# A change to a kernel

A Trainium2 kernel in Tile for eight cores. Each change is traced through the code before it is run; then its result is given, and at the end why.

## The inputs

From the reference program:

~~~python
D_MODEL = 1024
BATCH = 1
SEQ = 128
DEPTH = 1
DEC_BATCH = 1
DEC_SEQ = 1024
PAST_LEN = 128
GRID_W = 64
D_FOURIER = 512
N_FOURIER_GROUPS = 8
FOURIER_GROUP = D_FOURIER // N_FOURIER_GROUPS
D_RWKV = D_MODEL - D_FOURIER
HEAD_SIZE = 64
N_RWKV_HEADS = D_RWKV // HEAD_SIZE
DECAY_LORA = 64
ICLR_LORA = 64
GATE_LORA = 128
D_RWKV_IN = 3 * D_RWKV + 2 * DECAY_LORA + 2 * ICLR_LORA + GATE_LORA
D_IN = D_FOURIER + D_RWKV_IN
D_FF = 2816
N_MOD = 9
RMS_EPS = 1e-6
GN_EPS = 64e-5
kernel_name = 'hybrid_fnet_rwkv7_diffusion_step'
_drawn_inputs = setup_float32
def setup_float32(seed: int = 0) -> dict:
    key = jax.random.key(0)
    ks = jax.random.split(key, 32)
    f32 = jnp.float32
    def nrm(k, shape, s):
        return jax.random.normal(k, shape, f32) * s
    def unif(k, shape, lo, hi):
        return jax.random.uniform(k, shape, f32, lo, hi)
    L = DEPTH
    st_shape = (DEC_BATCH, DEPTH, N_RWKV_HEADS, HEAD_SIZE, HEAD_SIZE)
    return {
        'x_prompt': nrm(ks[0], (BATCH, SEQ, D_MODEL), 1.0),
        'x_sample': nrm(ks[1], (DEC_BATCH, DEC_SEQ, D_MODEL), 1.0),
        'state_fwd': nrm(ks[2], st_shape, 0.5),
        'state_bwd': nrm(ks[3], st_shape, 0.5),
        'c': nrm(ks[4], (DEC_BATCH, D_MODEL), 1.0),
        'c_ctx': nrm(ks[5], (D_MODEL,), 1.0),
        'w_mod': nrm(ks[6], (L, D_MODEL, N_MOD * D_MODEL), 0.5 * D_MODEL ** -0.5),
        'b_mod': nrm(ks[7], (L, N_MOD * D_MODEL), 0.02),
        'norm_g': 1.0 + nrm(ks[8], (L, 3, D_MODEL), 0.05),
        'ffn_w_gate': nrm(ks[9], (L, 2, D_MODEL, D_FF), D_MODEL ** -0.5),
        'ffn_w_up': nrm(ks[10], (L, 2, D_MODEL, D_FF), D_MODEL ** -0.5),
        'ffn_w_down': nrm(ks[11], (L, 2, D_FF, D_MODEL), D_FF ** -0.5),
        'w_in': nrm(ks[12], (L, D_MODEL, D_IN), D_MODEL ** -0.5),
        'shift_mu': unif(ks[13], (L, D_RWKV_IN), 0.2, 0.8),
        'decay_w0': unif(ks[14], (L, 2, D_RWKV), -6.0, -1.0),
        'decay_w2': nrm(ks[15], (L, 2, DECAY_LORA, D_RWKV), 0.5 * DECAY_LORA ** -0.5),
        'iclr_a0': nrm(ks[16], (L, 2, D_RWKV), 0.1),
        'iclr_a2': nrm(ks[17], (L, 2, ICLR_LORA, D_RWKV), 0.5 * ICLR_LORA ** -0.5),
        'gate_g2': nrm(ks[18], (L, GATE_LORA, D_RWKV), GATE_LORA ** -0.5),
        'k_k': 0.85 + nrm(ks[19], (L, D_RWKV), 0.05),
        'k_a': 1.0 + nrm(ks[20], (L, D_RWKV), 0.05),
        'r_k': nrm(ks[21], (L, D_RWKV), 0.1),
        'ln_x_w': 1.0 + nrm(ks[22], (L, D_RWKV), 0.05),
        'ln_x_b': nrm(ks[23], (L, D_RWKV), 0.02),
        'w_out': nrm(ks[24], (L, D_MODEL, D_MODEL), D_MODEL ** -0.5),
        'final_norm': 1.0 + nrm(ks[25], (D_MODEL,), 0.05),
    }
def setup_float32(seed=0):
    import zlib
    import numpy as np
    out = dict(_drawn_inputs(seed))
    spreads = {}
    factors = {'state_fwd': 8.0, 'state_bwd': 8.0, 'ln_x_w': 8.0, 'ln_x_b': 34.479}
    for name, (base, spread) in spreads.items():
        noise = np.random.default_rng([zlib.crc32(name.encode()), seed]).standard_normal(out[name].shape)
        drawn = base * np.exp(spread * noise) if base else spread * noise
        out[name] = jnp.asarray(drawn.astype(out[name].dtype))
    for name, factor in factors.items():
        out[name] = (out[name] * factor).astype(out[name].dtype)
    return out
def setup_inputs():
    return {k: jnp.asarray(v).astype(jnp.bfloat16) for k, v in setup_float32(0).items()}
~~~

## The kernel

This version passes the check below. Parts that the changes do not touch are left out, as marked.

~~~python
import math
import ml_dtypes
import numpy as np
import concourse.bass as bass
from concourse import mybir
from concourse.kernels.custom_comms.mesh import (
    tile_mesh_allgather_device,
    tile_mesh_alltoall_device,
)
_MESH = ("core_a", "core_b", "hbm")
_ALL = [list(range(8))]
ACT = mybir.ActivationFunctionType
ALU = mybir.AluOpType
BF = mybir.dt.bfloat16
F32 = mybir.dt.float32
LAM = math.exp(-0.5)
ND = 1024
NFF = 2816
NM = 22
NRING = 19
def input_shard_spec():
    last2 = (None, _MESH)
    return {
        "x_prompt": (None, _MESH, None),
# ... lines 25 to 32 stand in the diff
        "iclr_a2": (None, None, None, _MESH),
        "gate_g2": (None, None, _MESH),
        "k_k": last2,
        "k_a": last2,
        "r_k": last2,
        "ln_x_w": last2,
        "ln_x_b": last2,
    }
def _consts():
    eye = np.eye(128, dtype=np.float32)
    e64 = np.eye(64, dtype=np.float32)
    z64 = np.zeros((64, 64), np.float32)
    e2 = np.block([[e64, e64], [e64, e64]])
    blk = np.kron(np.eye(2, dtype=np.float32), np.ones((64, 64), np.float32))
    ones = np.full((128, 128), 1.0 / ND, np.float32)
# ... lines 48 to 55 left out
    scan = np.ones((128, 18, 66), np.float32)
    scan[:, :, 0] = 0.0
    cls = f(np.arange(128)[:, None] % 4 == np.arange(4)[None, :])
    parts = [eye, ones, e2, cls, blk, maskx, maskz, i64, -i64, scan.reshape(128, -1)]
    names = ["eye", "ones", "e2", "cls", "blk", "maskx", "maskz", "i64", "ni64", "scan"]
# ... lines 61 to 86 left out
def bc(ap, axis, n):
    a = ap.unsqueeze(axis)
    shape = list(a.shape)
    shape[axis] = n
    return a.to_broadcast(shape)
def kernel(tc, ins, outs):
# ... lines 93 to 97 left out
    from contextlib import ExitStack
    es = ExitStack()
    with es:
        per = es.enter_context(tc.sbuf_pool(name="per", bufs=1))
        ring = es.enter_context(tc.sbuf_pool(name="ring", bufs=NRING))
        tmp = es.enter_context(tc.sbuf_pool(name="tmp", bufs=3))
        pp = es.enter_context(tc.psum_pool(name="pp", bufs=1))
        def sb(shape, dt, name):
            return per.tile(shape, dt, name=name)
        def ps(shape, dt=F32, tag="mm", bufs=4):
            return pp.tile(shape, dt, name=tag, tag=tag, bufs=bufs)
        flip = [0]
        def cp(out, in_, eng=None):
            if eng is None:
                flip[0] ^= 1
                eng = "v" if flip[0] else "s"
            if eng == "v":
                nc.vector.tensor_copy(out, in_)
            elif eng == "s":
                nc.scalar.copy(out, in_)
            else:
                nc.gpsimd.tensor_copy(out, in_)
# ... lines 120 to 126 stand in the diff
            o, w = offs[n]
            return cm[:, o : o + w]
        eye = C_("eye")
        x_in = sb([128, ND], BF, "x_in")
        xp_big = sb([72, ND], BF, "xp_in")
# ... lines 132 to 145 stand in the diff
            dma(out=out, in_=in_)
            if small:
                small.pop(0)()
        def wtile(gate=None):
            w = ring.tile([128, 4096], BF, name="w")
            if gate is not None:
                nc.vector.tensor_copy(
                    w[0:1, :].rearrange("p (q x) -> p q x", q=16)[:, :, 0], bc(gate, 1, 16)
                )
            return w
        def load_cols(src, c0, n, gate=None):
            w = wtile(gate)
            wv = w[:].rearrange("p (k c) -> p k c", k=8)
            s = src.rearrange("(k p) c -> p k c", p=128)
            for h in range(4):
                wdma(
                    out=wv[:, 2 * h : 2 * h + 2, 0:n],
# ... lines 163 to 169 stand in the diff
        nc.gpsimd.memset(a2bd[:], 0.0)
        g2 = sb([128, 64], BF, "g2")
        lnw = sb([128, 64], BF, "lnw")
        lnb = sb([128, 64], BF, "lnb")
        st_in = sb([128, 64], BF, "st_in")
        dft = sb([128, 9, 2, 128], BF, "dft")
        def later(out, in_):
            small.append(lambda: dma(out=out, in_=in_))
        def pair_row(r, a):
# ... lines 179 to 228 stand in the diff
            )
        xT = sb([128, 8, 144], F32, "xT")
        for hf in range(2):
            tp = ps([128, 4, 144], BF)
            for q in range(4):
                k = hf * 4 + q
                nc.tensor.transpose(
                    tp[:, q, 0:128], x_in[:, k * 128 : k * 128 + 128], eye[:]
                )
                nc.tensor.transpose(
# ... lines 239 to 245 stand in the diff
            q = tmp.tile(shape, F32, name=nm + "q", bufs=2)
            nc.vector.tensor_scalar(
                out=y[:].bitcast(I32), in0=x.bitcast(I32), scalar1=-0.5, scalar2=1597463007.0, op0=ALU.mult, op1=ALU.add
            )
            for _ in range(2):
                nc.vector.tensor_tensor(out=q[:], in0=y[:], in1=y[:], op=ALU.mult)
                nc.vector.scalar_tensor_tensor(out=q[:], in0=x, scalar=-0.5, in1=q[:], op0=ALU.mult, op1=ALU.mult)
# ... lines 253 to 287 stand in the diff
            for a, b, s in pieces:
# ... lines 289 to 295 stand in the diff
                )
        def ffn_load(f, gate):
            gs, us, ds = [], [], [None] * 4
            s = ins["ffn_w_down"][0, f].rearrange("(k p) c -> p k c", p=128)
            def down(ks, pairs):
                w = wtile(gate[0])
                out = []
                for j, pr in enumerate(pairs):
                    nk = 16 if ks == 0 else 6
                    wv = w[:, j * 1536 : j * 1536 + nk * 256].rearrange("p (k c) -> p k c", c=256)
                    for h in range(0, nk, 4):
                        e = min(nk, h + 4)
                        wdma(out=wv[:, h:e, :], in_=s[:, ks + h : ks + e, pr * 256 : pr * 256 + 256])
                    out.append(wv)
                return out
            def go():
                for b in range(6):
                    n = 512 if b < 5 else 256
                    for lst, nm in ((gs, "ffn_w_gate"), (us, "ffn_w_up")):
                        g = None if f == 0 and b == 0 and not us and not gs[1:] and nm == "ffn_w_gate" else gate[0]
                        lst.append(load_cols(ins[nm][0, f], 512 * b, n, g))
                        yield
                    if stream_after and b == 1:
                        small.extend(stream_after.pop())
                for p in (0, 2):
                    (lo,) = down(0, [p])
                    yield
                    h0, h1_ = down(16, [p, p + 1])
                    yield
                    (l1,) = down(0, [p + 1])
                    ds[p], ds[p + 1] = (lo, h0), (l1, h1_)
                    yield
            return (gs, us, ds), go()
        def take(gen, n=99):
            for _ in range(n):
                if next(gen, gen) is gen:
                    break
        FULL = [(0, 144, 0)]
        def ffn_up(h, w):
            gs, us, ds = w
            act = tmp.tile([128, NM, 144], BF, name="act", bufs=1)
            split = 3
            gus = [ps([128, 2, 144]) for _ in range(split)]
            def mms(gu, m, a, b):
                for j, wt in enumerate((gs, us)):
                    for k in range(8):
                        mm(
                            gu[:, j, a:b],
                            wt[m // 4][:, k, (m % 4) * 128 : (m % 4) * 128 + 128],
                            h[:, k, a:b],
                            start=(k == 0),
                            stop=(k == 7),
                        )
            def post(gu, m):
                sg = tmp.tile([128, 144], BF, name="sg")
                nc.scalar.activation(sg[:], gu[:, 0, :], ACT.Silu)
                nc.vector.tensor_tensor(out=act[:, m, :], in0=gu[:, 1, :], in1=sg[:], op=ALU.mult)
            for a, b, _ in HALF:
                for m in range(split):
                    mms(gus[m], m, a, b)
                    if a:
                        post(gus[m], m)
            for m in range(split, NM):
                gu = ps([128, 2, 144])
                mms(gu, m, 0, 144)
                post(gu, m)
            return act
        def down_mms(acc, act, ds, m, a, b):
            lo, hi_ = ds[m // 2]
            for k in range(NM):
                wv, kk_ = (lo, k) if k < 16 else (hi_, k - 16)
                mm(
                    acc[:, 0 : b - a],
                    wv[:, kk_, (m % 2) * 128 : (m % 2) * 128 + 128],
                    act[:, k, a:b],
                    start=(k == 0),
# ... lines 372 to 378 stand in the diff
        pair_row(1, ins["iclr_a0"][0:1])
        for q, nm in enumerate(("k_k", "k_a", "r_k")):
            pair_row(2 + q, twice(ins[nm][0:1]))
        for q in range(3):
# ... lines 383 to 388 stand in the diff
            later(a2bd[h, h], ins["iclr_a2"][0, d])
        later(g2[:], ins["gate_g2"][0])
        later(lnw[:], ins["ln_x_w"][0].partition_broadcast(128))
# ... lines 392 to 412 stand in the diff
        nc.vector.tensor_copy(smu[:], VT[:, 62:65])
        nc.vector.tensor_scalar(
            out=smu[0:64, :], in0=VT[0:64, 62:65], scalar1=-1.0, scalar2=1.0, op0=ALU.mult, op1=ALU.add
        )
        sml = sb([128, 3, 7], F32, "sml")
        for q in range(3):
            col = VT[:, 65 + q : 66 + q]
            nc.vector.tensor_scalar(
                out=sml[:, q, 0:1], in0=col, scalar1=-1.0, scalar2=1.0, op0=ALU.mult, op1=ALU.add
            )
            nc.vector.tensor_scalar(out=sml[:, q, 1:5], in0=C_("cls"), scalar1=col, scalar2=None, op0=ALU.mult)
            nc.vector.tensor_tensor(out=sml[:, q, 5:7], in0=sml[:, q, 1:3], in1=sml[:, q, 3:5], op=ALU.add)
            for j in range(7):
                nc.vector.tensor_scalar(
                    out=Dm[:, q, j, :], in0=eye, scalar1=sml[:, q, j : j + 1], scalar2=None, op0=ALU.mult
                )
        for q in range(3):
            nc.vector.tensor_scalar(
                out=Dx[:, q, :], in0=C_("e2"), scalar1=smu[:, q : q + 1], scalar2=None, op0=ALU.mult
            )
        Db = sb([64, 3, 4, 128], BF, "Db")
        smx = sb([64, 3, 4], F32, "smx")
        for q in range(3):
            col = VT[0:64, 62 + q : 63 + q]
            nc.vector.tensor_scalar(
                out=smx[:, q, 0:2], in0=C_("cls")[0:64, 2:4], scalar1=col, scalar2=None, op0=ALU.mult
            )
            nc.vector.scalar_tensor_tensor(
                out=smx[:, q, 2:4], in0=C_("cls")[0:64, 0:2], scalar=col, in1=smx[:, q, 0:2], op0=ALU.mult, op1=ALU.add
            )
            for j in range(4):
                nc.vector.tensor_scalar(
                    out=Db[:, q, j, :], in0=C_("e2")[0:64], scalar1=smx[:, q, j : j + 1], scalar2=None, op0=ALU.mult
                )
        vsc = sb([128, 5], F32, "vsc")
        nc.vector.tensor_scalar(
            out=vsc[:, 0:1], in0=VT[:, 60:61], scalar1=-0.5, scalar2=1.0, op0=ALU.mult, op1=ALU.add
        )
        nc.vector.tensor_scalar(out=vsc[:, 1:2], in0=VT[:, 59:60], scalar1=1024.0, scalar2=None, op0=ALU.mult)
        nc.vector.tensor_scalar(out=vsc[:, 2:4], in0=VT[:, 57:59], scalar1=0.5, scalar2=None, op0=ALU.mult)
        nc.vector.tensor_scalar(out=vsc[:, 4:5], in0=VT[:, 60:61], scalar1=0.5, scalar2=None, op0=ALU.mult)
        g2h = sb([128, 2, 64], BF, "g2h")
        nc.vector.tensor_scalar(out=g2h[:, 0, :], in0=g2[:], scalar1=0.5, scalar2=None, op0=ALU.mult)
# ... lines 456 to 478 stand in the diff
            ap = t[:, o : o + n]
            return ap.rearrange(pat, **kw) if pat else ap
        ch = lambda t, o: sub(t, o, 1152, "p (c x) -> p c x", x=64)
        ch2 = lambda t, o: sub(t, o, 2304, "p (c a x) -> p c a x", a=2, x=64)
        ch3 = lambda t, o: sub(t, o, 3456, "p (c a x) -> p c a x", a=3, x=64)
# ... lines 484 to 513 left out
        hs = slice(64, 128)
# ... lines 515 to 517 left out
        nc.gpsimd.tensor_copy(Bc[:, :, 1, :], bc(C_("ni64"), 1, 18))
        nc.gpsimd.tensor_copy(AR[:, :, 2, :], bc(C_("i64"), 1, 18))
# ... lines 520 to 527 left out
        def shift(X):
            flat = X.rearrange("p r a t -> p (r a t)")
            seg = X.rearrange("p r a t -> p (r a) t")
            def mv(j, step, d, s_, eng):
                eng(out=d[64 + j : 128 : step], in_=s_[j:64:step])
            q0, q1 = nc.sync.dma_start, nc.gpsimd.dma_start
            mv(0, 4, flat[:, 1:3528], flat[:, 0:3527], q0)
            mv(1, 4, flat[:, 0:3527], flat[:, 1:3528], q0)
            mv(2, 4, seg[:, :, 65:129], seg[:, :, 0:64], q0)
            mv(3, 4, seg[:, :, 0:64], seg[:, :, 65:129], q0)
# ... lines 538 to 544 stand in the diff
        cp(sL, pl[:], "v")
        fl = lambda t: t.rearrange("p r a t -> p r (a t)")
        tile_mesh_allgather_device(
            tc, fl(rL), sL.rearrange("p a t -> p (a t)"), "R p f -> S p R f", replica_groups=_ALL
        )
        for i in range(4):
            pr = ps([128, 3, 144])
            for j, w in enumerate((wr, wk, wv_)):
                for k in range(8):
                    mm(pr[:, j, :], w[:, k, i * 128 : i * 128 + 128], h2[:, k, :], start=(k == 0), stop=(k == 7))
            for e in range(2):
                hs = slice(64 * e, 64 * e + 64)
                eng = "v" if e == 0 else "s"
                cp(
# ... lines 559 to 562 left out
                cp(sX[0:64, 2 * i + e, :, 130:146], pr[hs, :, 128:144], eng)
        tile_mesh_alltoall_device(tc, fl(RX[0:64]), fl(sX[0:64]), replica_groups=_ALL)
        shift(RX)
        for i in range(0, 4, 2):
            pr = ps([128, 2, 144])
            for j in range(2):
                for k in range(8):
                    mm(pr[:, j, :], wu[:, k, (i + j) * 128 : (i + j) * 128 + 128], h2[:, k, :], start=(k == 0), stop=(k == 7))
            for e in range(2):
                cp(
# ... lines 573 to 576 left out
        tile_mesh_alltoall_device(tc, rU[0:64], sU[0:64], replica_groups=_ALL)
        gate = RX[64:65, 7, 2, 144:145]
        for hf in range(2):
            nc.vector.tensor_copy(v8[hf][0:1, 0:2049:2048], bc(gate, 1, 2))
            for q in range(2):
                dma(
# ... lines 583 to 585 left out
        nc.vector.tensor_copy(dft[0:1, 0, 0, 0:1], gate)
        dma(out=dft[:].rearrange("p a b c -> p (a b c)"), in_=cdft_d[:, :])
        w_out_t = []
        for hh in range(2):
            w = wtile(gate)
            nc.vector.tensor_copy(
                w[64:65, :].rearrange("p (q x) -> p q x", q=16)[:, :, 0], bc(gate, 1, 16)
            )
            wv2 = w[:].rearrange("p (k c) -> p k c", k=4)
            src = ins["w_out"][0].rearrange("(two r p) c -> two p r c", two=2, p=64)
            for e in range(2):
                for r in range(0, 4, 2):
                    dma(out=wv2[64 * e : 64 * e + 64, r : r + 2, :], in_=src[e, :, 4 * hh + r : 4 * hh + r + 2, :])
            w_out_t.append(wv2)
# ... lines 600 to 605 stand in the diff
            D = [Dm[:, a, j, :] for j in range(7)]
            src = lambda r0, r1, x0, x1: rL[:, r0:r1, a, x0:x1]
            kw = dict(start=False, stop=True, skip_group_check=True)
            for g in range(2):
                P = ps([128, 512], tag=tags[g], bufs=NB[tags[g]])
                Pv = P[:].rearrange("p (r q x) -> p r q x", r=4, q=2)
                R = 4 * g
                mm(P[:].rearrange("p (r t) -> p r t", r=4), D[0], src(R, R + 4, 0, 128), start=True, stop=True)
                s4 = src(R, R + 4, 0, 128).rearrange("p r (q x) -> p r q x", q=2)
                mm(Pv[:, :, :, 1:64], D[1], s4[:, :, :, 0:63], **kw)
                mm(Pv[:, :, :, 0:63], D[2], s4[:, :, :, 1:64], **kw)
                mm(Pv[:, :, 1, :], D[3], src(R, R + 4, 0, 64), **kw)
                lo = 1 if g == 0 else 0
                mm(Pv[:, lo:4, 0, :], D[3], src(R + lo - 1, R + 3, 64, 128), **kw)
                mm(Pv[:, :, 0, :], D[4], src(R, R + 4, 64, 128), **kw)
                hi = 3 if g == 1 else 4
                mm(Pv[:, 0:hi, 1, :], D[4], src(R + 1, R + 1 + hi, 0, 64), **kw)
                yield g, P[:]
            P = ps([128, 128], tag=tags[2], bufs=NB[tags[2]])
            Pv = P[:].rearrange("p (r x) -> p r x", r=8)
            mm(Pv, D[0], src(0, 8, 128, 144), start=True, stop=True)
            mm(Pv[:, :, 1:16], D[5], src(0, 8, 128, 143), **kw)
            mm(Pv[:, 1:8, 0:1], D[5], src(0, 7, 143, 144), **kw)
            mm(Pv[:, :, 0:15], D[6], src(0, 8, 129, 144), **kw)
            mm(Pv[:, 0:7, 15:16], D[6], src(1, 8, 128, 129), **kw)
            yield 2, P[:]
        def mixX(a):
            low = slice(0, 64)
            D = [Db[low, a, j, :] for j in range(4)]
            src = lambda r0, r1, x0, x1: RX[low, r0:r1, a, x0:x1]
            kw = dict(start=False, stop=True, skip_group_check=True)
            for g in range(2):
                P = ps([128, 512])
                Pv = P[:].rearrange("p (r q x) -> p r q x", r=4, q=2)
# ... lines 640 to 642 left out
                mm(Pv[:, lo:4, 0, :], D[0], src(R + lo - 1, R + 3, 65, 129), **kw)
                hi = 3 if g == 1 else 4
                mm(Pv[:, 0:hi, 1, :], D[1], src(R + 1, R + 1 + hi, 0, 64), **kw)
                yield g, P[:]
            P = ps([128, 128])
            Pv = P[:].rearrange("p (r x) -> p r x", r=8)
            mm(P[:], Dx[:, a, :], RX[:, :, a, 130:146], start=True, stop=True)
            mm(Pv[:, 1:8, 0:1], D[2], src(0, 7, 145, 146), **kw)
            mm(Pv[:, 0:7, 15:16], D[3], src(1, 8, 130, 131), **kw)
            yield 2, P[:]
        CG = [(0, 8), (8, 16), (16, 18)]
        HS = [slice(0, 64), slice(64, 128)]
        tt = nc.vector.tensor_tensor
        ET = mybir.EngineType
        def w_mm(g):
# ... lines 658 to 660 left out
            nc.scalar.activation(kdT[:, t0:t1], P[:, 0 : t1 - t0], ACT.Tanh, bias=vsc[:, 2:3], scale=0.5)
# ... lines 662 to 703 left out
        def products(g, P):
            (t0, t1), (c0, c1) = GC[g], CG[g]
            sl = slice(t0, t1)
# ... lines 707 to 715 left out
        order.enter_context(tc.manual_schedule(engines={ET.PE}))
        with tc.manual_schedule(engines={ET.Activation, ET.DVE}):
# ... lines 718 to 765 left out
        for (c0, c1), (t0, t1) in zip(CG, GC):
# ... lines 767 to 772 left out
        for c0 in range(0, 18, 2):
# ... lines 774 to 779 left out
        for c0 in range(0, 18, 4):
# ... lines 781 to 814 left out
        def tr(src, I=I64):
# ... lines 816 to 848 left out
        for c0, c1 in G3:
# ... lines 850 to 909 left out
        for _ in rest:
            pass
        for c0 in [0, 12, 4, 8, 16]:
# ... lines 913 to 926 left out
        for c0 in [0, 12, 4, 8, 16]:
# ... lines 928 to 947 left out
        for _ in per_chunk(nfn, lambda a, b, P: cp(NN[:, a:b], P, "s")):
# ... lines 949 to 987 left out
        chf = pp.tile([128, 8, 64], F32, name="chf")
        chb = pp.tile([128, 8, 64], F32, name="chb")
        yps = pp.tile([128, 8, 64], F32, name="yps")
# ... lines 991 to 1015 left out
        def y_part(R, o, final, first=True):
# ... lines 1017 to 1024 left out
        def y_out(Rs, src):
# ... lines 1026 to 1049 left out
            for p in range(0, n, 2):
# ... lines 1051 to 1058 left out
                if m == 2:
                    a, b = Rs[p : p + 2]
                    cp(sM[64:128, a : b + 1 : b - a, 0:128], tp[64:128], "v" if p else "s")
                else:
                    cp(sM[64:128, :, 128:144], tp[64:128, 0, :].rearrange("p (r x) -> p r x", r=8), "s")
# ... lines 1064 to 1068 left out
        def prompt_end():
            P = ps([64, 128], BF)
            nc.tensor.transpose(P[:], fin[:], eye)
            fst = sb([64, 128], BF, "fst")
            cp(fst[:], P[:], "v")
            fsa = sb([64, 8, 128], BF, "fsa")
            tile_mesh_allgather_device(tc, fsa[:], fst[:], "R p f -> S p R f", replica_groups=_ALL)
            for d in range(2):
                dma(
# ... lines 1078 to 1080 left out
        for i in range(15):
            step(i, 15 - i, False)
            next(four, 0)
            if i == 1:
                step(16, 17, False)
                for R in (3, 4, 2, 5, 1, 6, 0, 7):
                    y_part(R, yps[:, R, :], False, R == 3)
# ... lines 1088 to 1091 left out
            if i == 4:
                prompt_end()
                nc.scalar.activation(dum[:, 0:1], fin[0:1, 0:1], ACT.Silu)
            if i == 5:
                fill.append(y_out([8], [yp8[:]]))
            if i in (9, 11, 13):
                Rs = {9: (3, 4), 11: (2, 5), 13: (1, 6)}[i]
                for R in Rs:
                    y_part(R, yps[:, R, :], True)
                if i < 13:
                    fill.append(y_out(Rs, [yps[:, R, :] for R in Rs]))
            for _ in range(2):
                if fill and next(fill[0], fill) is fill:
                    fill.pop(0)
        for R in (0, 7):
            y_part(R, yps[:, R, :], True)
        for g in fill:
            take(g)
        Rs = (1, 6, 0, 7)
        take(y_out(Rs, [yps[:, R, :] for R in Rs]))
        take(four)
        take(gen2, 3)
        order.close()
        tile_mesh_alltoall_device(tc, rM, sM, replica_groups=_ALL)
        gate2[0] = rM[0:1, 0, 0:1]
        take(gen2)
        h3 = h_tile()
        for hi, (a, b, pieces) in enumerate(HALF):
            for m in range(8):
                acc = ps([128, 72])
                for r in range(8):
                    mm(
                        acc[:],
                        w_out_t[r // 4][:, r % 4, m * 128 : m * 128 + 128],
                        rM[:, r, a:b],
                        start=(r == 0),
# ... lines 1128 to 1134 stand in the diff
            ms = ms[0:72, 0, 0:1]
            op = ps([72, 1024], BF, tag="yps" if hi else "fo", bufs=1)
            t = tmp.tile([128, 8, 72], BF, name="t", bufs=2)
            sqs = []
            def finish(m):
                nc.tensor.transpose(op[:, m * 128 : m * 128 + 128], t[:, m, :], eye[:])
                mm(ms, sqs[m][:], C_("ones")[:, 0:1], start=(m == 0), stop=(m == 7))
            for m in range(8):
                acc = ps([128, 72])
                down_mms(acc, act, w2[2], m, a, b)
                resid_add(m, acc, 2, pieces, a)
                nc.scalar.activation(t[:, m, :], xT[:, m, a:b], ACT.Copy, scale=VT[:, 49 + m : 50 + m])
                sq = tmp.tile([128, 72], BF, name="sqf", bufs=4)
                nc.scalar.square(sq[:], xT[:, m, a:b])
                sqs.append(sq)
# ... lines 1150 to 1153 left out
            me = tmp.tile([72, 2], F32, name="mef", bufs=2)
            nc.vector.tensor_scalar(out=me[:, 0:1], in0=ms, scalar1=1e-6, scalar2=None, op0=ALU.add)
            rs = rsqrt(me[:, 0:1], [72, 1], "fn")
            yS = x_in if hi == 0 else xp_big
            nc.vector.tensor_scalar(out=yS[0:72, 0:512], in0=op[:, 0:512], scalar1=rs[:, 0:1], scalar2=None, op0=ALU.mult)
            nc.scalar.activation(yS[0:72, 512:1024], op[:, 512:1024], ACT.Copy, scale=rs[:, 0:1])
            ys = outs[1][0].rearrange("(r p) c -> p r c", p=128)
            for hf in range(2):
                sl = slice(512 * hf, 512 * hf + 512)
                g = wtile()[0:72, :].rearrange("p (r c) -> p r c", r=8)
                tile_mesh_allgather_device(tc, g, yS[0:72, sl], "R p f -> S p R f", replica_groups=_ALL)
                if hi == 0:
                    dma(out=ys[0:72, :, sl], in_=g)
                else:
                    dma(out=ys[72:128, :, sl], in_=g[0:56])
                    dma(out=outs[0][0].rearrange("(r p) c -> p r c", p=16)[:, :, sl], in_=g[56:72])
~~~

## The check

Each version is built for the chip and then run in the instruction-level simulator with its race detector on. The run must end, and the outputs must be finite and agree with the reference within bounds. A version can fail by a data race, a semaphore race, a deadlock, NaN or inf, wrong values, a read of memory that it has not written, or a refusal by the build. The simulator fills memory that was never written with NaN and refuses most reads of bytes that still belong to an earlier tile. Tile gives a tile its slot at its first write; tiles of one tag take their slots in the order in which the code first writes them, while other ready work may be reordered; a deadlock over slots is found when the kernel is built.

## Change 1, to the kernel above

~~~diff
--- before.py
+++ after.py
@@ -25,8 +25,9 @@
         "x_sample": (None, _MESH, None),
         "state_fwd": (None, None, _MESH, None, None),
         "state_bwd": (None, None, _MESH, None, None),
-        "w_mod": (None, None, _MESH),
-        "b_mod": last2,
+        "c": last2,
+        "c_ctx": (_MESH,),
+        "w_mod": (None, _MESH, None),
         "decay_w0": (None, None, _MESH),
         "decay_w2": (None, None, None, _MESH),
         "iclr_a0": (None, None, _MESH),
@@ -120,7 +121,8 @@
         mm = nc.tensor.matmul
         dma = nc.sync.dma_start
         adma = nc.scalar.dma_start
-        V = sb([57, 128], BF, "V")
+        V = sb([34, 128], BF, "V")
+        V3 = sb([72, 128], BF, "V3")
         V2 = sb([11, 128], BF, "V2")
         cm = sb([128, main_np.shape[1]], BF, "cm")
         def C_(n):
@@ -132,14 +134,14 @@
         xp_in = xp_big[0:16, :]
         def rows(dst, r, n, ap, eng):
             eng(out=dst[r : r + n, :], in_=ap.rearrange("(k p) -> k p", p=128))
-        rows(V, 0, 8, ins["c"][0], adma)
-        rows(V, 8, 8, ins["c_ctx"][:], adma)
+        rows(V, 0, 1, ins["c"][0], adma)
+        rows(V, 1, 1, ins["c_ctx"][:], adma)
         adma(out=cm[:, 0:256], in_=cmain_d[:, 0:256])
         adma(out=x_in[:], in_=ins["x_sample"][0])
         adma(out=xp_in[:], in_=ins["x_prompt"][0])
-        rows(V, 16, 9, ins["b_mod"][0], adma)
-        adma(out=V[25:49, :], in_=ins["norm_g"][0].rearrange("n (k p) -> (n k) p", p=128))
-        rows(V, 49, 8, ins["final_norm"][:], adma)
+        adma(out=V[2:26, :], in_=ins["norm_g"][0].rearrange("n (k p) -> (n k) p", p=128))
+        rows(V, 26, 8, ins["final_norm"][:], adma)
+        rows(V3, 0, 72, ins["b_mod"][0], adma)
         small = []
         stream_after = []
         def wdma(out, in_):
@@ -163,7 +165,26 @@
                     in_=s[:, 2 * h : 2 * h + 2, c0 : c0 + n],
                 )
             return wv
-        wm = [load_cols(ins["w_mod"][0], 384 * b, 384) for b in range(3)]
+        def wm_load(w, c0, n):
+            for e in range(0, n, 1792):
+                x = min(1792, n - e)
+                dma(out=w[:, e : e + x], in_=ins["w_mod"][0][:, c0 + e : c0 + e + x])
+        wm = [wtile() for _ in range(3)]
+        wm_load(wm[0], 0, 2048)
+        pid = nc.sync.partition_id()
+        wg, wup, wd = [wtile() for _ in range(3)]
+        def gated(w, gate):
+            nc.vector.tensor_copy(
+                w[0:1, :].rearrange("p (q x) -> p q x", q=16)[:, :, 0], bc(gate, 1, 16)
+            )
+        w1v = []
+        for w, nm in ((wg, "ffn_w_gate"), (wup, "ffn_w_up")):
+            v = w[:, 0:2816].rearrange("p (k c) -> p k c", k=8)
+            src = ins[nm][0, 0].rearrange("(k p) c -> p k c", p=128)
+            for h in (0, 4):
+                dma(out=v[:, h : h + 4, :], in_=src[:, h : h + 4, bass.ds(pid * 352, 352)])
+            w1v.append(v)
+        KD = [128, 128, 96]
         w2bd = sb([128, 128], BF, "w2bd")
         a2bd = sb([128, 128], BF, "a2bd")
         nc.gpsimd.memset(w2bd[:], 0.0)
@@ -179,50 +200,55 @@
             later(V2[r : r + 1, :].rearrange("p (a x) -> p a x", a=2), a)
         def twice(a):
             return bc(a, 1, 2)
-        nc.scalar.activation(V[0:16, :], V[0:16, :], ACT.Silu)
-        vt_ps = ps([128, 57], BF)
-        nc.tensor.transpose(vt_ps[:], V[:], eye[0:57, 0:57])
+        nc.scalar.activation(V[0:2, :], V[0:2, :], ACT.Silu)
+        first = ExitStack()
+        first.enter_context(tc.manual_schedule(engines={mybir.EngineType.PE}))
+        vt_ps = ps([128, 34], BF)
+        nc.tensor.transpose(vt_ps[:], V[:], eye[0:34, 0:34])
         VT = sb([128, 68], F32, "VT")
-        sc = sb([128, 16], BF, "sc")
-        nc.vector.tensor_copy(sc[:], vt_ps[:, 0:16])
-        nc.vector.tensor_copy(VT[:, 0:57], vt_ps[:])
-        scv = sc[:].rearrange("p (b k) -> p b k", b=2)
-        mps = ps([128, 9, 2])
-        for j in range(9):
-            for k in range(8):
-                mm(
-                    mps[:, j, :],
-                    wm[j // 3][:, k, (j % 3) * 128 : (j % 3) * 128 + 128],
-                    scv[:, :, k],
-                    start=(k == 0),
-                    stop=(k == 7),
-                )
-        modl = sb([128, 18], F32, "modl")
-        nc.vector.tensor_tensor(
-            out=modl[:].rearrange("p (j b) -> p j b", b=2),
-            in0=mps[:],
-            in1=bc(VT[:, 16:25], 2, 2),
-            op=ALU.add,
-        )
-        moda = sb([128, 8, 18], F32, "moda")
-        tile_mesh_allgather_device(
-            tc, moda[:], modl[:], "R p f -> S p R f", replica_groups=_ALL
-        )
-        mod = moda[:].rearrange("p r (j b) -> p (r j) b", b=2)
-        gsc = sb([128, 3, 8, 2], F32, "gsc")
-        gg = sb([128, 3, 8, 2], F32, "gg")
-        for n in range(3):
+        sc = sb([128, 2], BF, "sc")
+        nc.vector.tensor_copy(sc[:], vt_ps[:, 0:2])
+        nc.vector.tensor_copy(VT[:, 25:57], vt_ps[:, 2:34])
+        scr = tmp.tile([128, NM, 144], BF, name="act", bufs=1)[:].rearrange("p m t -> p (m t)")
+        ma1 = scr[:, 0:512].bitcast(F32).rearrange("p (r f) -> p r f", r=8)
+        mp1 = scr[:, 512:576].bitcast(F32)
+        rtmp = scr[:, 576:1344].bitcast(F32).rearrange("p (k t) -> p k t", k=8)
+        ma2 = wm[0][:, 2048:3840].bitcast(F32).rearrange("p (r f) -> p r f", r=8)
+        mp2 = wm[0][:, 3840:4064].bitcast(F32)
+        mod1 = sb([128, 16, 2], F32, "mod1")
+        mod2 = sb([128, 56, 2], F32, "mod2")
+        bm = sb([128, 72], F32, "bm")
+        def mod_part(srcs, mp, ma, mod, b0):
+            P = ps([128, 112])
+            j = 0
+            for w, n in srcs:
+                for e in range(0, n, 128):
+                    mm(P[:, 2 * j : 2 * j + 2], w[:, e : e + 128], sc[:], start=True, stop=True)
+                    j += 1
+            nc.vector.tensor_copy(mp, P[:, 0 : 2 * j])
+            tile_mesh_allgather_device(tc, ma, mp, "R p f -> S p R f", replica_groups=_ALL)
+            m2 = mod[:].rearrange("p j b -> p (j b)")
+            nc.vector.tensor_reduce(
+                out=m2, in_=ma.rearrange("p r f -> p f r"), axis=mybir.AxisListType.X, op=ALU.add
+            )
+            nc.vector.tensor_tensor(out=mod[:], in0=mod[:], in1=bc(bm[:, b0 : b0 + j], 2, 2), op=ALU.add)
+        def mods(b0, b1):
+            return mod1[:, b0:b1, :] if b1 <= 16 else mod2[:, b0 - 16 : b1 - 16, :]
+        gsc = [sb([128, 8, 2], F32, f"gsc{n}") for n in range(3)]
+        gg = [sb([128, 8, 2], F32, f"gg{n}") for n in range(3)]
+        def mk_gsc(n):
             nc.vector.scalar_tensor_tensor(
-                out=gsc[:, n],
-                in0=mod[:, (3 * n + 1) * 8 : (3 * n + 2) * 8, :],
+                out=gsc[n][:],
+                in0=mods((3 * n + 1) * 8, (3 * n + 2) * 8),
                 scalar=1.0,
                 in1=bc(VT[:, 25 + 8 * n : 33 + 8 * n], 2, 2),
                 op0=ALU.add,
                 op1=ALU.mult,
             )
+        def mk_gg(n):
             nc.vector.tensor_scalar(
-                out=gg[:, n],
-                in0=mod[:, (3 * n + 2) * 8 : (3 * n + 3) * 8, :],
+                out=gg[n][:],
+                in0=mods((3 * n + 2) * 8, (3 * n + 3) * 8),
                 scalar1=(1.0 if n == 1 else 0.5),
                 scalar2=None,
                 op0=ALU.mult,
@@ -239,7 +265,13 @@
                     tp[:, q, 128:144], xp_in[:, k * 128 : k * 128 + 128], eye[0:16, 0:16]
                 )
             cp(xT[:, hf * 4 : hf * 4 + 4, :], tp[:])
+        bm_ps = ps([128, 72], BF)
+        nc.tensor.transpose(bm_ps[:], V3[:], eye[0:72, 0:72])
+        nc.vector.tensor_copy(bm[:], bm_ps[:])
+        mod_part([(wm[0], 2048)], mp1, ma1, mod1, 0)
+        mk_gsc(0)
         HALF = [(0, 72, [(0, 72, 0)]), (72, 144, [(72, 128, 0), (128, 144, 1)])]
+        THIRD = [(0, 48, [(0, 48, 0)]), (48, 96, [(48, 96, 0)]), (96, 144, [(96, 128, 0), (128, 144, 1)])]
         I32 = mybir.dt.int32
         def rsqrt(x, shape, nm):
             y = tmp.tile(shape, F32, name=nm + "y", bufs=2)
@@ -253,35 +285,36 @@
                 nc.vector.scalar_tensor_tensor(out=y[:], in0=q[:], scalar=1.5, in1=y[:], op0=ALU.add, op1=ALU.mult)
             return y
         rms_tiles = {}
-        def rms_half(hi):
-            a, b, _ = HALF[hi]
-            ms = ps([128, 72])
-            for k in range(0, 8, 2):
-                sq = tmp.tile([128, 2, 72], BF, name="sq")
-                nc.scalar.square(sq[:], xT[:, k : k + 2, a:b])
-                for e in range(2):
-                    mm(ms[:], C_("ones"), sq[:, e, :], start=(k + e == 0), stop=(k + e == 7))
+        def rms(a, b):
+            n = b - a
+            ms = ps([128, 72])[:, 0:n]
+            for k in range(0, 8, 4):
+                sq = tmp.tile([128, 4, 72], BF, name="sq", bufs=2)[:, :, 0:n]
+                if k:
+                    nc.vector.tensor_tensor(out=sq, in0=xT[:, k : k + 4, a:b], in1=xT[:, k : k + 4, a:b], op=ALU.mult)
+                else:
+                    nc.scalar.square(sq, xT[:, k : k + 4, a:b])
+                for e in range(4):
+                    mm(ms, C_("ones"), sq[:, e, :], start=(k + e == 0), stop=(k + e == 7))
             me = tmp.tile([128, 72], F32, name="me", bufs=2)
-            nc.vector.tensor_scalar(out=me[:], in0=ms[:], scalar1=1e-6, scalar2=None, op0=ALU.add)
-            rs = rsqrt(me[:], [128, 72], "rs")
-            t = tmp.tile([128, 8, 72], BF, name="t", bufs=2)
+            nc.vector.tensor_scalar(out=me[:, 0:n], in0=ms, scalar1=1e-6, scalar2=None, op0=ALU.add)
+            rs = rsqrt(me[:, 0:n], [128, n], f"rs{n}")
+            t = tmp.tile([128, 8, 72], BF, name="t", bufs=2)[:, :, 0:n]
             for k in (0, 4):
                 nc.vector.tensor_tensor(
                     out=t[:, k : k + 4], in0=xT[:, k : k + 4, a:b], in1=bc(rs[:], 1, 4), op=ALU.mult
                 )
             return t
-        def norm_half(n, h, hi):
-            t = rms_half(hi)
-            o = HALF[hi][0]
+        def norm(n, h, a, b, pieces):
+            t = rms(a, b)
             for k in range(8):
-                for a, b, s in HALF[hi][2]:
-                    sca, shi = gsc[:, n, k, s : s + 1], mod[:, 3 * n * 8 + k, s : s + 1]
+                for x, y, s in pieces:
+                    sca, shi = gsc[n][:, k, s : s + 1], mods(3 * n * 8 + k, 3 * n * 8 + k + 1)[:, 0, s : s + 1]
+                    o, i = h[:, k, x - a : y - a], t[:, k, x - a : y - a]
                     if k % 3 != 2:
-                        nc.vector.tensor_scalar(
-                            out=h[:, k, a:b], in0=t[:, k, a - o : b - o], scalar1=sca, scalar2=shi, op0=ALU.mult, op1=ALU.add
-                        )
+                        nc.vector.tensor_scalar(out=o, in0=i, scalar1=sca, scalar2=shi, op0=ALU.mult, op1=ALU.add)
                     else:
-                        nc.scalar.activation(h[:, k, a:b], t[:, k, a - o : b - o], ACT.Identity, bias=shi, scale=sca)
+                        nc.scalar.activation(o, i, ACT.Identity, bias=shi, scale=sca)
         def h_tile():
             return tmp.tile([128, 8, 144], BF, name="h", bufs=1)
         def resid_add(m, acc, n, pieces, o):
@@ -289,7 +322,7 @@
                 nc.vector.scalar_tensor_tensor(
                     out=xT[:, m, a:b],
                     in0=acc[:, a - o : b - o],
-                    scalar=gg[:, n, m, s : s + 1],
+                    scalar=gg[n][:, m, s : s + 1],
                     in1=xT[:, m, a:b],
                     op0=ALU.mult,
                     op1=ALU.add,
@@ -372,7 +405,6 @@
                     stop=(k == NM - 1),
                 )
         mu = ins["shift_mu"]
-        pid = nc.sync.partition_id()
         later(cm[:, 256:1024], cmain_d[:, 256:1024])
         later(cm[:, 1024:], cmain_d[:, 1024:])
         pair_row(0, ins["decay_w0"][0:1])
@@ -383,6 +415,89 @@
             pair_row(5 + q, twice(mu[0:1, bass.ds(pid * 64 + 512 * q, 64)]))
         for q in range(3):
             later(V2[8 + q : 9 + q, :], mu[0:1, 1536 + 128 * q : 1664 + 128 * q])
+        h1 = h_tile()
+        hv = [
+            h1[:].rearrange("p k t -> p (k t)")[:, 384 * c : 384 * c + 384].rearrange("p (k t) -> p k t", k=8)
+            for c in range(3)
+        ]
+        v8_384 = lambda w: w[:, 0:3072].rearrange("p (r f) -> p r f", r=8)
+        hg = [v8_384(wtile()) for _ in range(3)]
+        actt = wtile()
+        actc = [actt[:, 1152 * c : 1152 * c + 1152].rearrange("p (m t) -> p m t", m=3) for c in range(3)]
+        snd = [v8_384(wtile()) for _ in range(3)]
+        rcv = [v8_384(wtile()) for _ in range(3)]
+        for c, (a, b, pieces) in enumerate(THIRD):
+            norm(0, hv[c], a, b, pieces)
+            tile_mesh_allgather_device(
+                tc, hg[c], hv[c].rearrange("p k t -> p (k t)"), "R p f -> S p R f", replica_groups=_ALL
+            )
+        gated(wd, mod1[0:1, 0, 0:1])
+        for k, n in enumerate(KD):
+            dma(
+                out=wd[0:n, 1024 * k : 1024 * k + 1024],
+                in_=ins["ffn_w_down"][0, 0][bass.ds(pid * 352 + 128 * k, n), :],
+            )
+        gated(wm[1], mod1[0:1, 0, 0:1])
+        wm_load(wm[1], 2048, 3584)
+        gated(wm[2], hg[0][0:1, 7, 383:384])
+        wm_load(wm[2], 5632, 3584)
+        win = ins["w_in"][0]
+        wL = load_cols(win, 2048, 384, hg[1][0:1, 7, 383:384])
+        wr = load_cols(win, 512, 512, hg[2][0:1, 7, 383:384])
+        def gate_up(c):
+            for m in range(3):
+                n = KD[m]
+                gu = [ps([128, 384]) for _ in range(2)]
+                for j in range(2):
+                    for k in range(8):
+                        mm(
+                            gu[j][0:n, :].rearrange("p (r t) -> p r t", r=8),
+                            w1v[j][:, k, 128 * m : 128 * m + n],
+                            hg[c][:, :, 48 * k : 48 * k + 48],
+                            start=(k == 0),
+                            stop=(k == 7),
+                        )
+                sg = tmp.tile([128, 384], BF, name="sg1", bufs=2)
+                nc.scalar.activation(sg[0:n], gu[0][0:n, :], ACT.Silu)
+                nc.vector.tensor_tensor(out=actc[c][0:n, m, :], in0=gu[1][0:n, :], in1=sg[0:n], op=ALU.mult)
+        def down1(c):
+            for m in range(8):
+                acc = ps([128, 384])
+                for k, n in enumerate(KD):
+                    mm(
+                        acc[:],
+                        wd[0:n, 1024 * k + 128 * m : 1024 * k + 128 * m + 128],
+                        actc[c][0:n, k, :],
+                        start=(k == 0),
+                        stop=(k == 2),
+                    )
+                cp(snd[c][:, :, 48 * m : 48 * m + 48], acc[:].rearrange("p (r t) -> p r t", r=8), "v" if m % 2 else "s")
+            tile_mesh_alltoall_device(tc, rcv[c], snd[c], replica_groups=_ALL)
+        def collect(c):
+            P = ps([128, 384], tag=("chf", "chb", "yps")[c], bufs=1)
+            for r in range(8):
+                mm(P[:], eye, rcv[c][:, r, :], start=(r == 0), stop=(r == 7))
+            Pv = P[:].rearrange("p (k t) -> p k t", k=8)
+            a, b, pieces = THIRD[c]
+            for x, y, e in pieces:
+                sl = slice(x - a, y - a)
+                nc.vector.tensor_tensor(
+                    out=rtmp[:, :, sl], in0=Pv[:, :, sl], in1=bc(gg[0][:, :, e], 2, y - x), op=ALU.mult
+                )
+            nc.vector.tensor_tensor(out=xT[:, :, a:b], in0=xT[:, :, a:b], in1=rtmp, op=ALU.add)
+        gate_up(0)
+        wk = load_cols(win, 1024, 512, actc[0][0:1, 2, 383:384])
+        while small:
+            small.pop(0)()
+        mod_part([(wm[1], 3584), (wm[2], 3584)], mp2, ma2, mod2, 16)
+        for n in range(3):
+            mk_gg(n)
+            if n:
+                mk_gsc(n)
+        gate_up(1)
+        wv_ = load_cols(win, 1536, 512, actc[1][0:1, 1, 383:384])
+        down1(0)
+        wu = load_cols(win, 0, 512, rcv[0][0:1, 7, 383:384])
         for d in range(2):
             h = slice(64 * d, 64 * d + 64)
             later(w2bd[h, h], ins["decay_w2"][0, d])
@@ -392,21 +507,25 @@
         later(lnb[:], ins["ln_x_b"][0].partition_broadcast(128))
         later(st_in[0:64], ins["state_fwd"][0, 0, 0])
         later(st_in[64:128], ins["state_bwd"][0, 0, 0])
-        hold, small[:] = small[:], []
-        stream_after.append(hold)
-        w1, gen = ffn_load(0, [modl[0:1, 0:1]])
-        take(gen)
         while small:
             small.pop(0)()
-        h1 = h_tile()
-        for hi in range(2):
-            norm_half(0, h1, hi)
-        act = ffn_up(h1, w1)
         vt_ps = ps([128, 11], BF)
         nc.tensor.transpose(vt_ps[:], V2[:], eye[0:11, 0:11])
         nc.vector.tensor_copy(VT[:, 57:68], vt_ps[:])
+        gate_up(2)
+        down1(1)
+        collect(0)
+        down1(2)
+        collect(1)
+        h2 = h_tile()
+        for c in range(2):
+            a, b, pieces = THIRD[c]
+            norm(1, h2[:, :, a:b], a, b, pieces)
+        collect(2)
+        a, b, pieces = THIRD[2]
+        norm(1, h2[:, :, a:b], a, b, pieces)
         dum = sb([1, 2], F32, "dum")
-        nc.scalar.activation(dum[:, 0:1], act[0:1, NM - 1, 143:144], ACT.Exp)
+        nc.scalar.activation(dum[:, 0:1], actc[2][0:1, 2, 383:384], ACT.Exp)
         Dm = sb([128, 3, 7, 128], BF, "Dm")
         Dx = sb([128, 3, 128], BF, "Dx")
         smu = sb([128, 3], F32, "smu")
@@ -456,23 +575,6 @@
         nc.vector.tensor_scalar(out=g2h[:, 1, :], in0=g2[:], scalar1=512.0, scalar2=None, op0=ALU.mult)
         rkb = sb([128, 1], BF, "rkb")
         nc.vector.tensor_copy(rkb[:], VT[:, 61:62])
-        for m in range(6):
-            acc = ps([128, 144])
-            down_mms(acc, act, w1[2], m, 0, 144)
-            resid_add(m, acc, 0, HALF[0][2] + HALF[1][2], 0)
-        h2 = h_tile()
-        for hi, (a, b, pieces) in enumerate(HALF):
-            for m in (6, 7):
-                acc = ps([128, 72])
-                down_mms(acc, act, w1[2], m, a, b)
-                resid_add(m, acc, 0, pieces, a)
-            norm_half(1, h2, hi)
-        win = ins["w_in"][0]
-        wL = load_cols(win, 2048, 384)
-        wr = load_cols(win, 512, 512)
-        wk = load_cols(win, 1024, 512)
-        wv_ = load_cols(win, 1536, 512)
-        wu = load_cols(win, 0, 512)
         Z9, Z10, Z6, Z4, v8a, v8b, Z5, Z2, Z1, Z3, Z8, Z7, Z11, Z12, Z22 = [wtile() for _ in range(15)]
         v8 = [v8a, v8b]
         def sub(t, o, n, pat=None, **kw):
@@ -538,7 +640,7 @@
             mv(2, 4, seg[:, :, 131:146], seg[:, :, 130:145], q1)
             mv(3, 4, seg[:, :, 130:145], seg[:, :, 131:146], q1)
         pl = ps([128, 3, 144])
-        for a, b, _ in HALF:
+        for a, b in ((0, 96), (96, 144)):
             for q in range(3):
                 for k in range(8):
                     mm(pl[:, q, a:b], wL[:, k, q * 128 : q * 128 + 128], h2[:, k, a:b], start=(k == 0), stop=(k == 7))
@@ -600,6 +702,7 @@
         gate2 = [gate]
         w2, gen2 = ffn_load(1, gate2)
         take(gen2, 2)
+        first.close()
         GC = [(0, 512), (512, 1024), (1024, 1152)]
         NB = {"mm": 4, "chf": 1, "chb": 1, "yps": 1}
         def mixL(a, tags=("mm", "mm", "mm")):
@@ -1128,7 +1231,7 @@
                         stop=(r == 7),
                     )
                 resid_add(m, acc, 1, pieces, a)
-            norm_half(2, h3, hi)
+            norm(2, h3[:, :, a:b], a, b, pieces)
         act = ffn_up(h3, w2)
         for hi, (a, b, pieces) in enumerate(HALF):
             ms = pp.tile([128, 8, 64], F32, name="chf" if hi else "chb")
~~~

### Trace

1. The hunks in order.
   - Shard spec: `c`, `c_ctx` become sharded, `w_mod` is sharded on rows, and `b_mod` becomes whole.
   - `V` has 34 rows; the new `V3` has 72.
   - `wm` loads are raw columns; `wg`, `wup`, `wd` hold one 352-wide FFN slice.
   - `mod_part` replaces the modulation block: scratch in the tag-"act" tile and in `wm[0]`; PE is put in manual order through `first`.
   - `bm` is transposed and `THIRD` is added.
   - `rms`/`norm` take any range: tags `sq`, `rs48*`, `t`.
   - `gg` becomes a list.
   - The first FFN is split over cores: `hg`, `actt`, `snd`, `rcv` on the ring; `collect` uses tags chf, chb, yps.
   - `w_in` loads move earlier with gates, the old FFN code goes, `pl` is split 96/48, `first.close()` is added, and the last norm call changes.

2. Shards. `w_mod` is `[1,128,9216]` per core, and `c[0]` has 128 elements, so `rows(V, 0, 1, ...)` gives k=1. Each core contracts its own 128 rows, and the sum over ranks comes from the allgather plus `tensor_reduce` over `p f r`. `b_mod` is 9216 = 72·128, filling `V3`. The bias is added once, after the sum.

3. `V` layout. Rows 0 and 1 are the conditionings, 2:26 `norm_g`, 26:34 `final_norm`. `VT[:, 25:57]` takes columns 2:34, so `norm_g` lies at 25:49 and `final_norm` at 49:57, which match `VT[:, 25 + 8 * n ...]` and `VT[:, 49 + m ...]`. Does anything still read `VT[:, 0:25]`? The old reader `VT[:, 16:25]` is removed; printed readers start at 25.

4. `mod_part` sizes. Part one: 2048/128 = 16 blocks, 32 columns; `ma1` has 512 bf16 = 256 f32 = 8·32, and `mp1` has 32 f32. Part two: 28+28 = 56 blocks, 112 columns; `ma2` has 1792 bf16 = 896 f32 = 8·112, and `mp2` has 112. `wm_load(wm[0], 0, 2048)` stops where `ma2` starts. P is 448 bytes, inside a bank. Does `start=True` on later blocks damage earlier ones? The Trainium skill (PSUM) says that flag clears bits, not data; nothing accumulates across blocks, so the values stay.

5. `mods` indices. For n=0, shift k and scale 8:16 are in `mod1`; gate 16:24 is `mod2[0:8]`. For n=1, shift 24+k becomes `mod2[8+k]`. For n=2, the gate 64:72 is `mod2[48:56]`. No request straddles 16. `gg[0]` is written after the second `mod_part` and before `collect(0)`; `gsc[0]` and `mod1` exist before `norm(0, ...)`.

6. FFN slices. 2816/8 = 352 = 128+128+96. `w[:, 0:2816]` is 8·352. Row loads of `wd` start at `pid*352 + 128*k`. These dynamic offsets are used by `nc.sync` DMAs, and `pid` comes from `nc.sync`. The move of `pid` puts it before its first use. For m=2, n=96: outputs `gu[j][0:96]`, `sg[0:96]`, `actc[c][0:96, 2, :]` are written, and `down1` reads exactly `[0:n]` of both operands. Rows 96:128 stay unwritten and unread.

7. Exchange layout. `hv[c]` is `(k t)` with t=48, 3·384 = 1152 in the `h` tile. `hg[c][:, :, 48k:48k+48]` is [128,8,48], 384 moving columns, 1536 bytes of PSUM. `snd[c][:, :, 48m:48m+48]` takes `(r t)`, slot r being the owner of those tokens. After alltoall, `rcv[c][:, r, :]` is rank r's partial sum in order `(m t)`; `collect` adds eight through `eye` in fp32 PSUM and views it `(k t)`. Partials round once to bf16, a mild loss.

8. `collect` pieces. c=0: 0:48; c=1: 48:96; c=2: 0:32 and 32:48 locally, with streams 0 and 1. All 48 columns of `rtmp` (768 bf16 = 384 f32) are written before the add reads them. One PSUM input per Vector instruction.

9. Ring, 19 slots, by first write: wm0, wg, wup, hg0–2 (6), wd 7, wm1 8, wm2 9, wL 10, wr 11, actt 12, wk 13, wv_ 14, snd0 15, rcv0 16, wu 17, snd1 18, rcv1 19, snd2 20, rcv2 21. The twentieth needs a release, such as that of wm0, whose last read is the reduce of `ma2`, before `gate_up(1)`. The twenty-first needs another release: `wg`, `wup` and hg end with `gate_up(2)`, wm1 and wm2 with `mod_part`; all precede `down1(2)`. Can a release wait on a later write? The `Z` tiles follow with five weights live, and wL frees at `pl`, which needs no `Z`. No cycle is found.

10. PE order under `first`. Every matmul's producer is earlier in code: wm1 hangs on `mod1`, wm2 on `hg[0]`, wk on `actc[0]`, wu on `rcv[0]`. The four "mm" banks are reused, each freed by the last read after its group. The tags chf, chb, yps have the same single buffer that other calls give them. `first.close()` precedes the second manual schedule.

11. Gates. `gated` writes row 0 at columns 0, 256, ..., 3840. For wm1 the loads cover 0:3584, so leftovers at 3584 and 3840 are never read by `mod_part` (n=3584). In `wd` all 3072 read columns are reloaded. The overlapping DMA is ordered behind the copy as a write after write.

12. Scratch lifetimes. `scr` shares tag "act" with one buffer; its last read is `collect(2)`, and the next "act" tile is written in `ffn_up(h3, ...)`. `h2` takes h1's slot after the allgather of `hv[2]`. The remote writes land in tiles only as the collective's own exchange allows; its code is not printed.

13. `small`. wL, wr and wk pop four each, then `while small` empties it; the second list is emptied before the V2 transpose. `rms` needs `ones`, columns 128:256 of `cm`, loaded at the start. `stream_after` stays empty and `go` tests it.

14. `pl` ranges 0:96 and 96:144 cover 144, each group complete before the next. Its three rows take 1728 bytes. New SBUF growth is about 3 KiB (sg1, rs48, sq, V3, mod2); a total cannot be formed because many allocations are left out.

15. No fault is met on the printed lines. The riskiest access is the alltoall into the reused ring slots of `rcv[2]`, closed by the releases in step 9; what remains open is the space total and the cost of seven more collectives. The forecast is a pass.

Verdict before the run: it passes the check (chance of passing: 75 in 100).

### Result

The version passed the check.

## Why change 1 passed

A near version read memory that it had not written, or went out of bounds:

~~~text
concourse.bass_interp.WorkerFailure: Worker process crashed during simulation: 1 (exit code 1), 2 (exit code 1), 3 (exit code 1), 4 (exit code 1), 6 (exit code 1), 7 (exit code 1), 8 (exit code 1)
Worker 1 raised RuntimeError: Attempt to read data for sbuf tensor bm_155 (id: 30) accessed memory that's uninitialized
(The other workers' errors are in this exception's `raised`, and on stderr.)
~~~

From that version to this one:

~~~diff
--- before.py
+++ after.py
@@ -266,8 +266,8 @@
                 )
             cp(xT[:, hf * 4 : hf * 4 + 4, :], tp[:])
-        mod_part([(wm[0], 2048)], mp1, ma1, mod1, 0)
         bm_ps = ps([128, 72], BF)
         nc.tensor.transpose(bm_ps[:], V3[:], eye[0:72, 0:72])
         nc.vector.tensor_copy(bm[:], bm_ps[:])
+        mod_part([(wm[0], 2048)], mp1, ma1, mod1, 0)
         mk_gsc(0)
         HALF = [(0, 72, [(0, 72, 0)]), (72, 144, [(72, 128, 0), (128, 144, 1)])]
@@ -445,20 +445,4 @@
         wL = load_cols(win, 2048, 384, hg[1][0:1, 7, 383:384])
         wr = load_cols(win, 512, 512, hg[2][0:1, 7, 383:384])
-        wk = load_cols(win, 1024, 512, actc[0][0:1, 2, 383:384])
-        while small:
-            small.pop(0)()
-        wv_ = load_cols(win, 1536, 512, actc[1][0:1, 1, 383:384])
-        wu = load_cols(win, 0, 512, rcv[0][0:1, 7, 383:384])
-        for d in range(2):
-            h = slice(64 * d, 64 * d + 64)
-            later(w2bd[h, h], ins["decay_w2"][0, d])
-            later(a2bd[h, h], ins["iclr_a2"][0, d])
-        later(g2[:], ins["gate_g2"][0])
-        later(lnw[:], ins["ln_x_w"][0].partition_broadcast(128))
-        later(lnb[:], ins["ln_x_b"][0].partition_broadcast(128))
-        later(st_in[0:64], ins["state_fwd"][0, 0, 0])
-        later(st_in[64:128], ins["state_bwd"][0, 0, 0])
-        while small:
-            small.pop(0)()
         def gate_up(c):
             for m in range(3):
@@ -503,4 +487,7 @@
             nc.vector.tensor_tensor(out=xT[:, :, a:b], in0=xT[:, :, a:b], in1=rtmp, op=ALU.add)
         gate_up(0)
+        wk = load_cols(win, 1024, 512, actc[0][0:1, 2, 383:384])
+        while small:
+            small.pop(0)()
         mod_part([(wm[1], 3584), (wm[2], 3584)], mp2, ma2, mod2, 16)
         for n in range(3):
@@ -509,5 +496,18 @@
                 mk_gsc(n)
         gate_up(1)
+        wv_ = load_cols(win, 1536, 512, actc[1][0:1, 1, 383:384])
         down1(0)
+        wu = load_cols(win, 0, 512, rcv[0][0:1, 7, 383:384])
+        for d in range(2):
+            h = slice(64 * d, 64 * d + 64)
+            later(w2bd[h, h], ins["decay_w2"][0, d])
+            later(a2bd[h, h], ins["iclr_a2"][0, d])
+        later(g2[:], ins["gate_g2"][0])
+        later(lnw[:], ins["ln_x_w"][0].partition_broadcast(128))
+        later(lnb[:], ins["ln_x_b"][0].partition_broadcast(128))
+        later(st_in[0:64], ins["state_fwd"][0, 0, 0])
+        later(st_in[64:128], ins["state_bwd"][0, 0, 0])
+        while small:
+            small.pop(0)()
         vt_ps = ps([128, 11], BF)
         nc.tensor.transpose(vt_ps[:], V2[:], eye[0:11, 0:11])
~~~

The fragile place is the order of `bm`, the transposed bias. `mod_part` reads it in its last line, `in1=bc(bm[:, b0 : b0 + j], 2, 2)`, and for the first call that is `bm[:, 0:16]`. In this version the three lines that transpose `V3` into `bm_ps` and copy it with `nc.vector.tensor_copy(bm[:], bm_ps[:])` stand before `mod_part([(wm[0], 2048)], mp1, ma1, mod1, 0)`.

In the near version they stand after that call. Tile takes dependencies from the order in which the code traces accesses, so a read traced before any write has no producer to wait for. The message says just that: the SBUF tensor `bm_155` was read while uninitialized.

The same edit moves the loads of `wk`, `wv_` and `wu` to points after the calls that write their gates. `actc[0]` and `actc[1]` are written in `gate_up`, `rcv[0]` in `down1(0)`. In the near version `load_cols` stood before the calls, so the gate copies would also have read tiles with no traced write. The one error printed is on `bm`, so what these reads alone would have done is not shown. In the passing order each gate follows its writer, and the second `mod_part` finds all 72 columns of `bm` written.

On a chip. No chip run of this version is shown, and a pass in the simulator leaves that open.

The trace in hindsight. The forecast was right. Step 10 came nearest for the loads, naming the producers: "wk on `actc[0]`, wu on `rcv[0]`"; it left out wv_ on `actc[1]`. The order of `bm` against the first `mod_part` was never tested; step 2 only says the bias is added after the sum. Step 9's five live weights are wL, wr, wk, wv_ and wu, and its order of first writes, recounted from wm0 to rcv2 21, agrees with the code. The pass settles the space total left open in steps 14 and 15, and it agrees with step 9, which found no cycle over the slots. Step 12 rested on the unprinted collective.

To carry over. When a block is moved or wrapped in a helper that reads a shared tile, check that the tile's first write stands earlier in the code than every call, including reads used only as load gates.
